# A change to a kernel

A Trainium2 kernel in Tile. Each change is traced through the code before it is run; then its result is given, and at the end why.

## The reference

~~~python
import jax, jax.numpy as jnp
from jax import lax
import numpy as np
D_MODEL = 1024
BATCH = 1
SEQ = 256
DEPTH = 2
MIX_WIDTH = D_MODEL
POOL_WIDTH = MIX_WIDTH // 2
POOL_WINDOWS = (2, 4, 8, 16)
N_POOL_GROUPS = len(POOL_WINDOWS)
POOL_GROUP = POOL_WIDTH // N_POOL_GROUPS
ATTN_WIDTH = MIX_WIDTH - POOL_WIDTH
HEAD_DIM = 64
N_HEADS = ATTN_WIDTH // HEAD_DIM
N_KV_HEADS = 2
GQA_GROUP = N_HEADS // N_KV_HEADS
WINDOW = 128
BLOCK = 128
Q_OFF = POOL_WIDTH
K_OFF = Q_OFF + N_HEADS * HEAD_DIM
V_OFF = K_OFF + N_KV_HEADS * HEAD_DIM
IN_WIDTH = V_OFF + N_KV_HEADS * HEAD_DIM
N_KEYS = 128
N_EXPERTS = N_KEYS * N_KEYS
PEER_HEADS = 8
PEER_TOPK = 16
D_KEY = 256
D_HALF = D_KEY // 2
PEER_CHUNK = 128
RMS_EPS = 1e-6
N_MOD = 6
kernel_name = "hybrid_pool_swa_peer_adaln_trunk"
def rms_norm(x, g):
    xf = x.astype(jnp.float32)
    y = xf * lax.rsqrt(jnp.mean(xf * xf, axis=-1, keepdims=True) + RMS_EPS)
    return (y * g.astype(jnp.float32)).astype(x.dtype)
def alibi_slopes(n_heads):
    return jnp.exp2(-8.0 * jnp.arange(1, n_heads + 1, dtype=jnp.float32) / n_heads)
def multiscale_pool(p, pool_w, pool_scale):
    B, S, _ = p.shape
    pg = p.reshape(B, S, N_POOL_GROUPS, POOL_GROUP)
    cs = jnp.cumsum(pg.astype(jnp.float32), axis=1)
    pos1 = jnp.arange(1, S + 1, dtype=jnp.float32)
    means = []
    for g, w in enumerate(POOL_WINDOWS):
        cg = cs[:, :, g]
        lag = jnp.pad(cg, ((0, 0), (w, 0), (0, 0)))[:, :S]
        means.append((cg - lag) / jnp.minimum(pos1, float(w))[None, :, None])
    pooled = jnp.stack(means, axis=2).astype(p.dtype) - pg
    mixed = jnp.einsum('bsgc,gcd->bsgd', pooled, pool_w)
    return mixed.reshape(B, S, POOL_WIDTH) * pool_scale
def band_blocks(t, nb):
    B = t.shape[0]
    tb = t.reshape(B, nb, BLOCK, N_KV_HEADS, HEAD_DIM)
    prev = jnp.pad(tb, ((0, 0), (1, 0), (0, 0), (0, 0), (0, 0)))[:, :nb]
    return jnp.concatenate([prev, tb], axis=2)
def sliding_window_attention(q, k, v, sinks):
    B, S = q.shape[:2]
    nb = S // BLOCK
    qb = q.reshape(B, nb, BLOCK, N_KV_HEADS, GQA_GROUP, HEAD_DIM)
    kb = band_blocks(k, nb)
    vb = band_blocks(v, nb)
    scores = jnp.einsum('bnqkgd,bnskd->bnkgqs', qb, kb,
                        preferred_element_type=jnp.float32) * (HEAD_DIM ** -0.5)
    qi = jnp.arange(BLOCK)[:, None]
    sj = jnp.arange(2 * BLOCK)[None, :]
    dist = qi + BLOCK - sj
    band_ok = (dist >= 0) & (dist < WINDOW)
    blk = jnp.arange(nb)[:, None, None]
    valid = band_ok[None] & ((blk > 0) | (sj[None] >= BLOCK))
    slopes = alibi_slopes(N_HEADS).reshape(N_KV_HEADS, GQA_GROUP)
    bias = -slopes[:, :, None, None] * dist.astype(jnp.float32)
    scores = jnp.where(valid[None, :, None, None], scores + bias[None, None], -jnp.inf)
    sink = sinks.astype(jnp.float32).reshape(N_KV_HEADS, GQA_GROUP)[None, None, :, :, None, None]
    sink = jnp.broadcast_to(sink, scores.shape[:-1] + (1,))
    probs = jax.nn.softmax(jnp.concatenate([scores, sink], axis=-1), axis=-1)[..., :-1]
    out = jnp.einsum('bnkgqs,bnskd->bnqkgd', probs.astype(v.dtype), vb)
    return out.reshape(B, S, N_HEADS * HEAD_DIM)
def peer_ffn(h, wq, subkeys, u, v):
    B, S, D = h.shape
    T = B * S
    hf = h.reshape(T, D)
    q = (hf @ wq).reshape(T, PEER_HEADS, 2, D_HALF)
    s = jnp.einsum('thpd,pnd->thpn', q, subkeys, preferred_element_type=jnp.float32)
    top_s, top_i = lax.top_k(s, PEER_TOPK)
    cand = top_s[:, :, 0, :, None] + top_s[:, :, 1, None, :]
    best_s, best_j = lax.top_k(cand.reshape(T, PEER_HEADS, PEER_TOPK * PEER_TOPK), PEER_TOPK)
    i1 = jnp.take_along_axis(top_i[:, :, 0], best_j // PEER_TOPK, axis=-1)
    i2 = jnp.take_along_axis(top_i[:, :, 1], best_j % PEER_TOPK, axis=-1)
    expert = (i1 * N_KEYS + i2).reshape(T, PEER_HEADS * PEER_TOPK)
    gate = jax.nn.softmax(best_s, axis=-1).reshape(T, PEER_HEADS * PEER_TOPK).astype(h.dtype)
    nc = T // PEER_CHUNK
    def expert_block(args):
        hc, ec, gc = args
        uc = jnp.take(u, ec, axis=0)
        a = jnp.einsum('cd,ced->ce', hc, uc)
        act = jax.nn.gelu(a, approximate=False) * gc
        vc = jnp.take(v, ec, axis=0)
        return jnp.einsum('ce,ced->cd', act, vc)
    out = lax.map(expert_block, (hf.reshape(nc, PEER_CHUNK, D),
                                 expert.reshape(nc, PEER_CHUNK, -1),
                                 gate.reshape(nc, PEER_CHUNK, -1)))
    return out.reshape(B, S, D)
def setup_inputs(seed: int = 0) -> dict:
    key = jax.random.key(seed)
    ks = jax.random.split(key, 20)
    f32 = jnp.float32
    nrm = lambda k, shape, s: jax.random.normal(k, shape, f32) * s
    return {
        "x": nrm(ks[0], (BATCH, SEQ, D_MODEL), 1.0),
        "c": nrm(ks[1], (BATCH, D_MODEL), 1.0),
        "w_ada": nrm(ks[2], (DEPTH, D_MODEL, N_MOD * D_MODEL), 0.5 * D_MODEL ** -0.5),
        "b_ada": nrm(ks[3], (DEPTH, N_MOD * D_MODEL), 0.02),
        "norm1_g": 1.0 + nrm(ks[4], (DEPTH, D_MODEL), 0.05),
        "norm2_g": 1.0 + nrm(ks[5], (DEPTH, D_MODEL), 0.05),
        "w_in": nrm(ks[6], (DEPTH, D_MODEL, IN_WIDTH), D_MODEL ** -0.5),
        "pool_w": nrm(ks[7], (DEPTH, N_POOL_GROUPS, POOL_GROUP, POOL_GROUP), POOL_GROUP ** -0.5),
        "pool_scale": 1.0 + nrm(ks[8], (DEPTH, POOL_WIDTH), 0.1),
        "q_norm_g": 1.0 + nrm(ks[9], (DEPTH, HEAD_DIM), 0.05),
        "k_norm_g": 1.0 + nrm(ks[10], (DEPTH, HEAD_DIM), 0.05),
        "attn_sinks": nrm(ks[11], (DEPTH, N_HEADS), 0.5),
        "mix_norm_g": 1.0 + nrm(ks[12], (DEPTH, MIX_WIDTH), 0.05),
        "w_out": nrm(ks[13], (DEPTH, MIX_WIDTH, D_MODEL), MIX_WIDTH ** -0.5),
        "peer_wq": nrm(ks[14], (DEPTH, D_MODEL, PEER_HEADS * D_KEY), D_MODEL ** -0.5),
        "peer_subkeys": nrm(ks[15], (DEPTH, 2, N_KEYS, D_HALF), D_HALF ** -0.5),
        "peer_u": nrm(ks[16], (DEPTH, N_EXPERTS, D_MODEL), D_MODEL ** -0.5),
        "peer_v": nrm(ks[17], (DEPTH, N_EXPERTS, D_MODEL), PEER_HEADS ** -0.5),
    }
def reference(x, c, w_ada, b_ada, norm1_g, norm2_g, w_in, pool_w, pool_scale, q_norm_g,
              k_norm_g, attn_sinks, mix_norm_g, w_out, peer_wq, peer_subkeys, peer_u, peer_v):
    B, S, D = x.shape
    cond = jax.nn.silu(c)
    for l in range(DEPTH):
        mod = (cond @ w_ada[l] + b_ada[l])[:, None, :]
        sh1, sc1, g1, sh2, sc2, g2 = jnp.split(mod, N_MOD, axis=-1)
        h = rms_norm(x, norm1_g[l]) * (1.0 + sc1) + sh1
        proj = h @ w_in[l]
        p = proj[..., :Q_OFF]
        q = proj[..., Q_OFF:K_OFF].reshape(B, S, N_HEADS, HEAD_DIM)
        k = proj[..., K_OFF:V_OFF].reshape(B, S, N_KV_HEADS, HEAD_DIM)
        v = proj[..., V_OFF:].reshape(B, S, N_KV_HEADS, HEAD_DIM)
        q = rms_norm(q, q_norm_g[l])
        k = rms_norm(k, k_norm_g[l])
        pool_out = multiscale_pool(p, pool_w[l], pool_scale[l])
        attn_out = sliding_window_attention(q, k, v, attn_sinks[l])
        y = jnp.concatenate([pool_out, attn_out], axis=-1).reshape(B, S, 2, MIX_WIDTH // 2)
        y = rms_norm(y, jnp.ones((MIX_WIDTH // 2,), jnp.float32)).reshape(B, S, MIX_WIDTH) * mix_norm_g[l]
        x = x + g1 * (y @ w_out[l])
        h2 = rms_norm(x, norm2_g[l]) * (1.0 + sc2) + sh2
        x = x + g2 * peer_ffn(h2, peer_wq[l], peer_subkeys[l], peer_u[l], peer_v[l])
    return x
_drawn_inputs = setup_inputs
def setup_inputs(seed=0):
    import zlib
    import numpy as np
    out = dict(_drawn_inputs(seed))
    spreads = {}
    factors = {'norm2_g': 3.08, 'q_norm_g': 5.081, 'k_norm_g': 5.027, 'attn_sinks': 8.0}
    for name, (base, spread) in spreads.items():
        noise = np.random.default_rng([zlib.crc32(name.encode()), seed]).standard_normal(out[name].shape)
        drawn = base * np.exp(spread * noise) if base else spread * noise
        out[name] = __import__('jax').numpy.asarray(drawn.astype(out[name].dtype))
    for name, factor in factors.items():
        out[name] = (out[name] * factor).astype(out[name].dtype)
    return out
~~~

## The kernel

This version passes the check below. Parts that the changes do not touch are left out, as marked.

~~~python
from contextlib import ExitStack
import concourse.bass as bass
import concourse.tile as tile
from concourse import mybir
from concourse._compat import with_exitstack
F32 = mybir.dt.float32
F16 = mybir.dt.float16
I32 = mybir.dt.int32
U16 = mybir.dt.uint16
AF = mybir.ActivationFunctionType
ALU = mybir.AluOpType
AX = mybir.AxisListType
L = 2
D = 1024
T = 256
P = 128
H = 8
EPS = 1e-6
WS = 256.0
VS = 16.0
GS = 16.0
NEG = -3.0e38
NTAIL = 5
NSC = 5
SMALL = 33
WP = 1
AP = 1
XAT = 3
TAT = 10
NCOL = 74
_INS = ["x", "cc", "adar", "win", "wout", "wq", "u", "v", "cols", "brow", "pw", "psc",
        "snk", "skt", "msk", "band", "cst", "iota", "ident16"]
class Arena:
    def __init__(self, ap, lo, hi):
        self.ap, self.at, self.hi = ap, lo, hi
    def f(self, n, dt=F32):
        w = n if dt in (F32, I32) else (n + 1) // 2
        w = (w + 7) // 8 * 8
        assert self.at + w <= self.hi, (self.at, w, self.hi)
        r = self.ap[:, self.at:self.at + w]
        self.at += w
        if dt != F32:
            r = r.bitcast(dt)
        return r[:, :n]
class Stream:
    def __init__(self, nc, items, raw, hl, ahead_dma, ahead_conv):
        self.nc, self.items, self.raw, self.hl = nc, items, raw, hl
        self.ad, self.ac = ahead_dma, ahead_conv
        self.nd = self.ncv = self.at = 0
        self.limit = len(items)
        self.dma_ins = []
        self.rt, self.ct = {}, {}
    def _dma(self, upto):
        while self.nd <= min(upto, len(self.items) - 1):
            if self.items[self.nd][3:]:
                t = self.hl.tile([P, 2048], F16, name="hlt", tag="hl").bitcast(F32)
            else:
                t = self.raw.tile([P, 1024], F32, name="rawt", tag="raw")
            self.dma_ins.append(self.nc.sync.dma_start(t, self.items[self.nd][0]).ins)
            self.rt[self.nd] = t
            self.nd += 1
    def split(self, r, scale, hi, lo, parts=1):
        w = 1024 // parts
        for c in range(0, 1024, w):
            c = slice(c, c + w)
            self.nc.scalar.activation(hi[:, c], r[:, c], AF.Copy, scale=scale)
            self.nc.vector.scalar_tensor_tensor(lo[:, c], in0=r[:, c], scalar=scale, in1=hi[:, c], op0=ALU.mult,
                                                op1=ALU.subtract)
    def _conv(self, upto):
        while self.ncv <= min(upto, self.limit, len(self.items) - 1):
            i = self.ncv
            self._dma(i)
            scale = self.items[i][1]
            if scale is not None:
                t = self.hl.tile([P, 2048], F16, name="hlt", tag="hl")
                hi, lo = t[:, :1024], t[:, 1024:]
                self.split(self.rt.pop(i), scale, hi, lo)
                self.ct[i] = (hi, lo)
            self.ncv += 1
    def get(self, kind):
        i = self.at
        assert self.items[i][2] == kind, (self.items[i][2], kind)
        self._dma(i + self.ad)
        self._conv(i + self.ac)
        self.at += 1
        return self.ct.pop(i) if self.items[i][1] is not None else self.rt.pop(i)
    def advance(self, ahead=None):
        self.limit = len(self.items)
        self._conv(self.at + (self.ac if ahead is None else ahead))
    def kind(self):
        return self.items[self.at][2] if self.at < len(self.items) else None
@with_exitstack
def trunk(ctx, tc, ins, out):
    nc = tc.nc
    act_e, dve, pe = nc.scalar, nc.vector, nc.tensor
    const = ctx.enter_context(tc.tile_pool(name="const", bufs=1))
    raw = ctx.enter_context(tc.tile_pool(name="raw", bufs=5))
    hl = ctx.enter_context(tc.tile_pool(name="hl", bufs=5))
    oh = ctx.enter_context(tc.tile_pool(name="oh", bufs=2))
    small = ctx.enter_context(tc.tile_pool(name="small", bufs=2))
    ps = ctx.enter_context(tc.tile_pool(name="ps", bufs=2, space=bass.MemoryType.PSUM))
    def pmm():
        return ps.tile([P, 512], F32, name="mm", tag="mm", bufs=2)
    def pacc():
        return ps.tile([P, 512], F32, name="acc", tag="acc", bufs=4)
    def pg():
        return ps.tile([P, 512], F32, name="g", tag="g", bufs=2)
    act = const.tile([P, P * T], F32, name="act")
    act3 = act.rearrange("p (i t) -> p i t", t=T)
    HALF = P * T // 2
    PRE = 10 * 1024
    FREE = PRE + 2560
    junk = act[:, PRE + 2048:PRE + 2304].bitcast(F16)
    x_sb = const.tile([P, 2, D], F32, name="x_sb")
    hbuf = const.tile([P, 2, 8, T], F16, name="hbuf")
    hhi, hlo = hbuf[:, 0], hbuf[:, 1]
    cst = const.tile([P, 256], F32, name="cst")
    ident, blk1 = cst[:, :128], cst[:, 128:256]
    id16 = const.tile([P, 128], F16, name="id16")
    iot = const.tile([P, 128, 2], F16, name="iot")
    iot16 = const.tile([P, 16], F16, name="iot16")
    ones = const.tile([P, 128], F32, name="ones")
    cols = const.tile([P, L, NCOL], F32, name="cols")
    cc = const.tile([P, 8], F32, name="cc")
    eps = const.tile([P, 1], F32, name="eps")
    cond = const.tile([P, 8], F32, name="cond")
    mod = const.tile([P, L, 4, 8], F32, name="mod")
    grow1 = const.tile([P, D], F32, name="grow1")
    acc_a = const.tile([P, D], F32, name="acc_a")
    pk = const.tile([P, 4, T], F16, name="pk")
    nc.sync.dma_start(cc, ins["cc"])
    nc.gpsimd.dma_start(cst, ins["cst"])
    nc.gpsimd.dma_start(cols, ins["cols"])
    nc.gpsimd.dma_start(id16, ins["ident16"])
    nc.gpsimd.dma_start(iot, ins["iota"])
    dve.memset(ones, 1.0)
    dve.memset(eps, EPS)
    def conv_items(a, n, s, kind):
        return [(a[j], s, kind) for j in range(n)]
    def spread(main, bg, lo, hi):
        o = list(main[:lo])
        n = hi - lo
        for i in range(n):
            o += bg[i * len(bg) // n:(i + 1) * len(bg) // n]
            o.append(main[lo + i])
        return o + list(main[hi:])
    SH1, SC1, G1, SH2, SC2, G2 = range(6)
    def ada_rows(l, c):
        return conv_items(ins["adar"][l, c], 8, None, ("row", l, c))
    items = []
    items += ada_rows(0, SC1) + ada_rows(0, SH1)
    items += conv_items(ins["win"][0], 10, None, "pre")
    vend = [0, 0]
    late = [t + (True,) for t in ada_rows(0, SC2)]
    items += conv_items(ins["wout"][0], 8, None, "pre")
    for n, t in enumerate(ada_rows(0, G1)):
        items += [t, late[n]] if n < NSC else [t]
    for n, t in enumerate(ada_rows(0, SH2)):
        items += [t, late[n]] if n >= NSC else [t]
    for l in range(L):
        if l == 1:
            items += conv_items(ins["wout"][1], 8, None, "pre")
        items += conv_items(ins["wq"][l], 16, WS, "w")
        uu = conv_items(ins["u"][l], 128, WS, "u")
        vv = conv_items(ins["v"][l], 128, VS, "v")
        if l == 0:
            uu = spread(uu, ada_rows(1, SC1) + ada_rows(1, SH1) + ada_rows(1, SC2), 8, 126)
            pre = conv_items(ins["win"][1], 10, None, "pre")
            vv = spread(vv, ada_rows(0, G2) + ada_rows(1, G1) + ada_rows(1, SH2) + pre, 66, 126)
        else:
            vv = spread(vv, ada_rows(1, G2), 66, 126)
        items += uu + vv
        vend[l] = len(items) - 1
    st = Stream(nc, items, raw, hl, 9, 3)
    st._dma(XAT)
    nc.sync.dma_start(x_sb, ins["x"])
    last = {}
    def rsqrt(out_ap, ss_ap, scale, n):
        v, t, y = (small.tile([P, 24], F32, name=nm, bufs=3)[:, :n] for nm in ("rs_v", "rs_t", "rs_y"))
        act_e.activation(y, ss_ap, AF.Ln, scale=scale, bias=eps)
        dve.tensor_scalar(v, ss_ap, scale, EPS, op0=ALU.mult, op1=ALU.add)
        last["act"] = act_e.activation(y, y, AF.Exp, scale=-0.5).ins
        dve.tensor_tensor(out=t, in0=y, in1=y, op=ALU.mult)
        dve.scalar_tensor_tensor(t, in0=t, scalar=-0.5, in1=v, op0=ALU.mult, op1=ALU.mult)
        dve.scalar_tensor_tensor(out_ap, in0=t, scalar=1.5, in1=y, op0=ALU.add, op1=ALU.mult)
    tabs = [act_e.activation(cond, cc, AF.Silu)]
    def load_exp_tables():
        with tc.issue_after(tabs[-1].ins):
            act_e.preload_act_table_set("natural_log_exp_and_others")
    SLOT = {SC1: 0, SH1: 1, SC2: 2, SH2: 3}
    GAIN = {SC1: 48, SC2: 56}
    def mod_finish(l, c, src, j0, n):
        o = mod[:, l, SLOT[c], j0:j0 + n]
        dve.tensor_tensor(out=o, in0=src, in1=cols[:, l, c * 8 + j0:c * 8 + j0 + n], op=ALU.add)
        if c in GAIN:
            dve.scalar_tensor_tensor(o, in0=o, scalar=1.0, in1=cols[:, l, GAIN[c] + j0:GAIN[c] + j0 + n],
                                     op0=ALU.add, op1=ALU.mult)
    ada_at = {}
    def ada_cols(l, c, acc, pt):
        for j in range(8):
            pe.matmul(pt[:, j:j + 1], lhsT=acc[:, j * 128:(j + 1) * 128], rhs=ones[:, 0:1], start=True,
                      stop=True)
        mod_finish(l, c, pt[:, 0:8], 0, 8)
    def ada_step(psum, dst=None, acc=None, pool=False, parts=1):
        acc = acc_a if acc is None else acc
        kind = st.kind()
        _, l, c = kind
        wt = st.get(kind)
        k = ada_at.get((l, c), 0)
        ada_at[(l, c)] = k + 1
        sc = cond[:, k:k + 1]
        row = c not in SLOT
        if k == 0 and row:
            nc.gpsimd.memset(acc, 0.0)
            nc.gpsimd.dma_start(acc[0:1, :], ins["brow"][l, 0 if c == G1 else 1])
        if pool:
            t = acc if k == 0 and not row else wt
            act_e.activation(t, wt, AF.Copy, scale=sc)
            if t is not acc:
                nc.gpsimd.tensor_tensor(out=acc, in0=acc, in1=t, op=ALU.add)
        elif k == 0 and not row:
            dve.tensor_scalar_mul(acc, wt, sc)
        else:
            for o in range(0, 1024, 1024 // parts):
                o = slice(o, o + 1024 // parts)
                last["ada"] = dve.scalar_tensor_tensor(acc[:, o], in0=wt[:, o], scalar=sc, in1=acc[:, o],
                                                       op0=ALU.mult, op1=ALU.add).ins
        if k < 7:
            return
        if not row:
            if psum is not None:
                ada_cols(l, c, acc, psum())
            return
        g = dst[c]
        for h in range(2):
            pt = psum()
            s = slice(h * 512, (h + 1) * 512)
            pe.matmul(pt, lhsT=ones, rhs=acc[:, s], start=True, stop=True)
            act_e.activation(g[:, s], pt, AF.Copy, scale=GROW[c])
    GROW = {G1: 1.0 / WS, G2: 1.0 / (VS * GS)}
    def mm_u(pt, w, hi, lo):
        wh, wl = (a.rearrange("p (k c) -> p k c", k=8) for a in w)
        n = 0
        for k in range(8):
            for a, b in ((wh, hi), (wh, lo), (wl, hi)):
                pe.matmul(pt, lhsT=a[:, k], rhs=b[:, k], start=n == 0, stop=n == 23)
                n += 1
    def mm_v(acc, w, ahi, alo, first, end):
        wh, wl = w
        for n, (a, b) in enumerate(((ahi, wh), (ahi, wl), (alo, wh))):
            for h in range(2):
                last["mm"] = pe.matmul(acc[h], lhsT=a, rhs=b[:, h * 512:(h + 1) * 512], start=first and n == 0,
                                       stop=end and n == 2).ins
    def residual(acc, grow, tmp, tt):
        for h in range(2):
            s = slice(h * 512, (h + 1) * 512)
            dve.tensor_tensor(out=tmp[h], in0=acc[h], in1=grow[:, s], op=ALU.mult)
            dve.tensor_tensor(out=x_sb[:, tt, s], in0=x_sb[:, tt, s], in1=tmp[h], op=ALU.add)
    def diag(tt, r):
        dg = act[:, PRE + 2304 + tt * 128:PRE + 2304 + tt * 128 + 128]
        last["dve"] = dve.tensor_scalar_mul(dg, ident, r).ins
        return dg
    def transposes(pts, src, r, ks, tt):
        dg = diag(tt, r)
        for n, k in enumerate(ks):
            o = (n % 2) * 256 + tt * 128
            pe.matmul(pts[n // 2][:, o:o + 128], lhsT=src[:, tt, k * 128:(k + 1) * 128], rhs=dg, start=True,
                      stop=True)
    class Norm:
        def __init__(self):
            self.pts = [[pmm(), pg()] for _ in range(2)]
            self.second = None
        def factors(self, tt):
            ss, s2, r = (small.tile([P, n], F32, name=nm) for n, nm in ((2, "n_ss"), (1, "n_s2"), (1, "n_r")))
            for h in range(2):
                act_e.activation(junk, x_sb[:, tt, h * 512:(h + 1) * 512], AF.Square,
                                 accum_out=ss[:, h:h + 1])
            dve.tensor_tensor(out=s2, in0=ss[:, 0:1], in1=ss[:, 1:2], op=ALU.add)
            rsqrt(r, s2, 1.0 / D, 1)
            return r
        def turn(self, tt, r):
            dg = diag(tt, r)
            for k in range(8):
                pe.matmul(self.pts[tt][k // 4][:, k % 4 * 128:k % 4 * 128 + 128],
                          lhsT=x_sb[:, tt, k * 128:(k + 1) * 128], rhs=dg, start=True, stop=True)
        def begin(self, product, accs, grow, tmp, extra=None):
            product(0)
            residual(accs[0], grow, tmp, 0)
            r = self.factors(0)
            product(1)
            self.banks = [pacc(), pacc()]
            with tc.issue_after(last["mm"]):
                self.turn(0, r)
                if extra is not None:
                    extra(self.banks[0])
            self.second = lambda: residual(accs[1], grow, tmp, 1)
        def affine(self, tts, hf, gcol, scol):
            ts = slice(tts[0] * 128, tts[-1] * 128 + 128)
            w = 128 * len(tts)
            for kp in range(4):
                f = hf[kp % 2][:, 2 * ts.start:2 * ts.stop]
                for kk in range(2):
                    k = kp * 2 + kk
                    for n, tt in enumerate(tts):
                        act_e.activation(f[:, kk * w + n * 128:kk * w + n * 128 + 128],
                                         self.pts[tt][k // 4][:, k % 4 * 128:k % 4 * 128 + 128],
                                         AF.Identity, scale=gcol[:, k:k + 1], bias=scol[:, k:k + 1])
                f3 = f.rearrange("p (k t) -> p k t", k=2)
                dve.tensor_copy(hhi[:, kp * 2:kp * 2 + 2, ts], f3)
                last["h"] = dve.tensor_tensor(out=hlo[:, kp * 2:kp * 2 + 2, ts], in0=f3,
                                              in1=hhi[:, kp * 2:kp * 2 + 2, ts], op=ALU.subtract).ins
        def products(self, ws, q, tts):
            o = q * 256
            ts = slice(tts[0] * 128, tts[-1] * 128 + 128)
            for k in range(8):
                for pt, w in zip(self.banks, ws[2 * q:2 * q + 2]):
                    wh, wl = (a.rearrange("p (k c) -> p k c", k=8) for a in w)
                    for n, (a, b) in enumerate(((wh, hhi), (wh, hlo), (wl, hhi))):
                        pe.matmul(pt[:, o + ts.start:o + ts.stop], lhsT=a[:, k], rhs=b[:, k, ts],
                                  start=k + n == 0, stop=k == 7 and n == 2)
        def finish(self, hf, gcol, scol, ws):
            if self.second is None:
                self.affine((0, 1), hf, gcol, scol)
                for q in range(2):
                    self.products(ws, q, (0, 1))
            else:
                self.second()
                self.affine((0,), hf, gcol, scol)
                self.products(ws, 0, (0,))
                self.turn(1, self.factors(1))
                self.products(ws, 1, (0,))
                self.affine((1,), hf, gcol, scol)
                for q in range(2):
                    self.products(ws, q, (1,))
            return [self.banks[c % 2][:, c // 2 * 256:c // 2 * 256 + 256] for c in range(4)]
    pre = []
    def take_pre(n, slot, parts=1):
        for o in range(slot, slot + n):
            h2 = act[:, o * 1024:o * 1024 + 1024].bitcast(F16)
            pre.append((h2[:, :1024], h2[:, 1024:]))
            st.split(st.get("pre"), WS, *pre[-1], parts)
    def mixer(l, norm):
        a = Arena(act, FREE, P * T)
        tmp = [act[:, PRE + 1024 + h * 512:PRE + 1536 + h * 512] for h in range(2)]
        msk = a.f(H * 256).rearrange("p (h s) -> p h s", h=H)
        pw = a.f(512)
        psc = a.f(512)
        snk = a.f(8)
        band = a.f(4 * 3 * 128).rearrange("p (g b t) -> p g b t", g=4, b=3)
        nsnk = a.f(8)
        def small_loads():
            nc.sync.dma_start(pw, ins["pw"][l])
            nc.sync.dma_start(snk, ins["snk"][l])
            nc.sync.dma_start(msk, ins["msk"])
            nc.sync.dma_start(band, ins["band"])
            nc.sync.dma_start(psc, ins["psc"][l])
            dve.tensor_scalar_mul(nsnk, snk, -1.0)
        gk = a.f(1)
        sq = a.f(5 * T).rearrange("p (c t) -> p c t", c=5)
        kraw, kT, vT, vt = a.f(T), a.f(T), a.f(T), a.f(T)
        qT = a.f(4 * T).rearrange("p (c t) -> p c t", c=4)
        A = a.f(256).rearrange("p (t k d) -> p t k d", t=2, k=2)
        rqk = a.f(20)
        y = a.f(2 * D).rearrange("p (t d) -> p t d", t=2)
        PT = [sq[:, 0:4].rearrange("p c t -> p (c t)").rearrange("p (j q) -> p j q", q=128),
              a.f(16 * 128).rearrange("p (j q) -> p j q", q=128)]
        S = [a.f(H * (128 + 128 * n)).rearrange("p (h s) -> p h s", h=H) for n in range(2)]
        mx = [a.f(8) for _ in range(2)]
        den = [a.f(8) for _ in range(2)]
        esk = [a.f(8) for _ in range(2)]
        pT = a.f(4 * T).rearrange("p (g t) -> p g t", g=4)
        z = [a.f(512) for _ in range(2)]
        yss = [a.f(2) for _ in range(2)]
        junk2 = a.f(512, F16)
        hf = [a.f(512) for _ in range(2)]
        if l == 0:
            norm = Norm()
            rs = [norm.factors(tt) for tt in range(2)]
            for n in range(TAT):
                ada_step(None, None, acc_a if n < 8 else grow1)
            with tc.issue_after(last["ada"]):
                ada_cols(0, SC1, acc_a, pacc())
                for tt in range(2):
                    norm.turn(tt, rs[tt])
            for _ in range(16 - TAT):
                ada_step(None, None, grow1)
            take_pre(2, 0)
            ada_cols(0, SH1, grow1, pacc())
            norm.banks = [pacc(), pacc()]
            st._dma(SMALL)
            with tc.issue_after(st.dma_ins[SMALL]):
                small_loads()
        else:
            small_loads()
        if l == 0:
            with tc.issue_after(last["ada"]):
                take_pre(2, 2)
        first = norm.finish(hf, mod[:, l, 0], mod[:, l, 1], [pre.pop(0) for _ in range(4)])
        with tc.issue_after(last["dve"]):
            dve.tensor_tensor(out=gk, in0=cols[:, l, 72:73], in1=cols[:, l, 73:74], op=ALU.mult)
            dve.tensor_scalar_mul(gk, gk, 0.125 / WS)
            if l == 0:
                dve.tensor_copy(iot16, iot[:, 0:16, 0])
        if l == 0:
            take_pre(6, 4)
        else:
            st.limit = st.at + 7
        take_pre(4, 0, WP)
        def tile():
            return pre.pop(0)
        def chunk(name):
            pt = pmm()[:, :T]
            mm_u(pt, tile(), hhi, hlo)
            return pt
        qss = pg()
        def sums(c):
            for tt in range(2):
                pe.matmul(qss[:, tt * 10 + c * 2:tt * 10 + c * 2 + 2], lhsT=sq[:, c, tt * 128:tt * 128 + 128],
                          rhs=blk1[:, 0:128:64], start=True, stop=True)
        pt, ptv = first[:2]
        act_e.activation(sq[:, 0], pt, AF.Square, scale=1.0 / WS)
        act_e.activation(kraw, pt, AF.Copy, scale=gk)
        act_e.activation(vT, ptv, AF.Copy, scale=1.0 / WS)
        sums(0)
        for c in range(4):
            pt = first[2 + c] if c < 2 else chunk(f"q{c}")
            act_e.activation(sq[:, 1 + c], pt, AF.Square, scale=1.0 / WS)
            dve.tensor_scalar_mul(qT[:, c], pt, 1.0 / WS)
            if c:
                sums(c)
        pp = {0: chunk("p0")}
        sums(4)
        rsqrt(rqk, qss[:, 0:20], 1.0 / 64, 20)
        dve.tensor_copy(A, rqk.rearrange("p (t c) -> p t c", t=2)[:, :, 0:2].unsqueeze(3).to_broadcast(
            [P, 2, 2, 64]))
        pt = pg()
        for tt in range(2):
            pe.matmul(pt[:, tt * 128:tt * 128 + 128], lhsT=A[:, tt].rearrange("p k d -> p (k d)"), rhs=ident,
                      start=True, stop=True)
        dve.tensor_tensor(out=kT, in0=kraw, in1=pt[:, :T], op=ALU.mult)
        pt = pg()
        for tt in range(2):
            pe.transpose(pt[:, tt * 128:tt * 128 + 128], vT[:, tt * 128:tt * 128 + 128], ident)
        act_e.copy(vt, pt[:, :T])
        def scores(n):
            w = 128 + 128 * n
            for hp in range(4):
                pt = pacc()
                for hh in range(2):
                    h = hp * 2 + hh
                    j, c = h // 4, h % 4
                    rows = slice(j * 64, j * 64 + 64)
                    pe.matmul(pt[:, hh * 256:hh * 256 + w], lhsT=qT[rows, c, n * 128:n * 128 + 128],
                              rhs=kT[rows, 0:w], start=True, stop=True)
                for hh in range(2):
                    h = hp * 2 + hh
                    i = n * 10 + (1 + h % 4) * 2 + h // 4
                    dve.scalar_tensor_tensor(S[n][:, h], in0=pt[:, hh * 256:hh * 256 + w],
                                             scalar=rqk[:, i:i + 1], in1=msk[:, h, 256 - w:256],
                                             op0=ALU.mult, op1=ALU.add)
                if hp % 2:
                    hs = slice(hp * 2 - 2, hp * 2 + 2)
                    dve.tensor_reduce(out=mx[n][:, hs], in_=S[n][:, hs], axis=AX.X, op=ALU.max)
                    dve.scalar_tensor_tensor(mx[n][:, hs], in0=mx[n][:, hs], scalar=-1.0, in1=nsnk[:, hs],
                                             op0=ALU.mult, op1=ALU.min)
                    for h in range(hp * 2 - 2, hp * 2 + 2):
                        act_e.activation(S[n][:, h], S[n][:, h], AF.Exp, bias=mx[n][:, h:h + 1],
                                         accum_out=den[n][:, h:h + 1])
            dve.tensor_tensor(out=esk[n], in0=snk, in1=mx[n], op=ALU.add)
            act_e.activation(esk[n], esk[n], AF.Exp)
            dve.tensor_tensor(out=den[n], in0=den[n], in1=esk[n], op=ALU.add)
            dve.reciprocal(den[n], den[n])
        def apply(n):
            m = 1 + n
            for q4 in range(2 * m):
                pt = pg()
                for e in range(4):
                    jj = q4 * 4 + e
                    h, s = jj // m, jj % m
                    pe.transpose(pt[:, e * 128:e * 128 + 128], S[n][:, h, s * 128:s * 128 + 128], ident)
                dst = PT[n][:, q4 * 4:q4 * 4 + 4].rearrange("p j q -> p (j q)")
                if q4 == 1:
                    act_e.copy(dst, pt)
                else:
                    dve.tensor_copy(dst, pt)
            o = pg()
            for h in range(H):
                j = h // 4
                for s in range(m):
                    pe.matmul(o[:, h * 64:h * 64 + 64], lhsT=PT[n][:, h * m + s],
                              rhs=vt[:, s * 128 + j * 64:s * 128 + j * 64 + 64], start=s == 0,
                              stop=s == m - 1)
            dve.tensor_tensor(out=y[:, n, 512:1024].rearrange("p (h d) -> p h d", h=H),
                              in0=o.rearrange("p (h d) -> p h d", h=H),
                              in1=den[n].unsqueeze(2).to_broadcast([P, H, 64]), op=ALU.mult)
            act_e.activation(junk, y[:, n, 512:1024], AF.Square, accum_out=yss[1][:, n:n + 1])
        def pool_chunk(g):
            pt = pp[g] if g in pp else chunk(f"p{g}")
            act_e.activation(pT[:, g], pt, AF.Copy, scale=1.0 / WS)
        scores(0)
        pool_chunk(0)
        pool_chunk(1)
        scores(1)
        pool_chunk(2)
        apply(0)
        pool_chunk(3)
        def y_half(h):
            pts = [pmm(), pg()]
            ks = range(4 * h, 4 * h + 4)
            for tt in range(2):
                r = small.tile([P, 1], F32, name="y_r")
                rsqrt(r, yss[h][:, tt:tt + 1], 1.0 / 512, 1)
                transposes(pts, y, r, ks, tt)
            for n in range(2):
                f = hf[n]
                for kk in range(2):
                    k = 4 * h + 2 * n + kk
                    act_e.activation(f[:, kk * 256:(kk + 1) * 256], pts[n][:, kk * 256:(kk + 1) * 256], AF.Copy,
                                     scale=cols[:, l, 64 + k:65 + k])
                f3 = f.rearrange("p (k t) -> p k t", t=T)
                ks = slice(4 * h + 2 * n, 4 * h + 2 * n + 2)
                dve.tensor_copy(hhi[:, ks], f3)
                last["y"] = dve.tensor_tensor(out=hlo[:, ks], in0=f3, in1=hhi[:, ks], op=ALU.subtract).ins
        apply(1)
        with tc.high_priority():
            for tt in range(2):
                pt = pacc()
                for g in range(4):
                    pe.matmul(pt[:, g * 128:g * 128 + 128], lhsT=pT[:, g, tt * 128:tt * 128 + 128],
                              rhs=pw[:, g * 128:g * 128 + 128], start=True, stop=True)
                if tt:
                    act_e.copy(z[tt], pt)
                else:
                    dve.tensor_copy(z[tt], pt)
            for tt in range(2):
                pt = pacc()
                for g in range(4):
                    gs = slice(g * 128, g * 128 + 128)
                    if tt == 0:
                        pe.matmul(pt[:, gs], lhsT=band[:, g, 0], rhs=z[0][:, gs], start=True, stop=True)
                    else:
                        pe.matmul(pt[:, gs], lhsT=band[:, g, 1], rhs=z[0][:, gs], start=True, stop=False)
                        pe.matmul(pt[:, gs], lhsT=band[:, g, 2], rhs=z[1][:, gs], start=False, stop=True)
                dve.tensor_tensor(out=y[:, tt, 0:512], in0=pt, in1=psc, op=ALU.mult)
                act_e.activation(junk2, y[:, tt, 0:512], AF.Square, accum_out=yss[0][:, tt:tt + 1])
            y_half(0)
        y_half(1)
        take_pre(4, 4, WP)
        if l == 0:
            acch = act[:, PRE:PRE + 1024]
            while isinstance(st.kind(), tuple):
                if st.kind()[2] == G1:
                    ada_step(pmm, {G1: grow1}, grow1, True)
                elif st.kind()[2] == SH2:
                    with tc.issue_after(last["y"]):
                        ada_step(None, None, acch, False, AP)
                else:
                    ada_step(None, None, None, False, AP)
        accs = [[pacc() for _ in range(2)] for _ in range(2)]
        tok = [slice(0, 128), slice(128, 256)]
        for k in range(4):
            w = pre.pop(0)
            for tt in range(2):
                mm_v(accs[tt], w, hhi[:, k, tok[tt]], hlo[:, k, tok[tt]], k == 0, False)
        ws = [pre.pop(0) for _ in range(4)]
        st.advance(4)
        def rest(tt):
            for k in range(4, 8):
                mm_v(accs[tt], ws[k - 4], hhi[:, k, tok[tt]], hlo[:, k, tok[tt]], False, k == 7)
        def extra(pt):
            ada_cols(0, SH2, acch, pt[:, 0:8])
            ada_cols(0, SC2, acc_a, pt[:, 8:16])
        norm = Norm()
        norm.begin(rest, accs, grow1, tmp, extra if l == 0 else None)
        st.limit = st.at + 4
        first = norm.finish(hf, mod[:, l, 2], mod[:, l, 3], [st.get("w") for _ in range(4)])
        st.advance()
        return first
    def peer(l, first):
        a = Arena(act, HALF, P * T)
        skt = a.f(256).rearrange("p (s n) -> p s n", s=2)
        nc.gpsimd.dma_start(skt, ins["skt"][l])
        sc = [a.f(16 * 128).rearrange("p (j n) -> p j n", j=16) for _ in range(2)]
        qj = [a.f(T) for _ in range(3)]
        tmp = [a.f(128) for _ in range(2)]
        V = [a.f(256).rearrange("p (j r) -> p j r", j=16) for _ in range(2)]
        I = [a.f(256, U16).rearrange("p (j r) -> p j r", j=16) for _ in range(2)]
        def top16(vals, idx, src, t):
            dve.max(vals[:, 0:8], src)
            dve.max_index(idx[:, 0:8], vals[:, 0:8], src)
            dve.match_replace(out=t, in_to_replace=vals[:, 0:8], in_values=src, imm_value=NEG)
            dve.max(vals[:, 8:16], t)
            dve.max_index(idx[:, 8:16], vals[:, 8:16], t)
        def picks():
            If = [a.f(256, F16).rearrange("p (j r) -> p j r", j=16) for _ in range(2)]
            cand = a.f(8 * 112).rearrange("p (h m) -> p h m", h=8)
            B = a.f(256).rearrange("p (h r) -> p h r", h=16)
            J = a.f(256, U16).rearrange("p (h r) -> p h r", h=16)
# ... lines 599 to 673 left out
        NPICK = 32 + 2 * 9 + 4 + 2 * 7
        def gates():
            for r in range(2):
                for t0 in range(0, T, 8):
                    pv = [pk[:, q, t0:t0 + 8].rearrange("p (c t) -> p c t", t=2).unsqueeze(2)
                          for q in range(4)]
                    lt = oh.tile([P, 4, 128, 2], F16, name="lt")
                    rt = oh.tile([P, 4, 64, 2], F16, name="rt", bufs=1)
                    rh = oh.tile([P, 4, 64, 2], F16, name="rh")
                    rl = oh.tile([P, 4, 64, 2], F16, name="rl")
# ... lines 684 to 705 left out
        def key_scores(j):
            nonlocal sps
            if j % 4 == 0:
                sps = [pacc(), pacc()]
            for tt in range(2):
                pe.matmul(sps[tt][:, (j % 4) * 128:(j % 4) * 128 + 128],
                          lhsT=qs[j][:, tt * 128:tt * 128 + 128], rhs=skt[:, j % 2], start=True, stop=True)
            if j % 4 == 3:
                for tt in range(2):
                    act_e.copy(sc[tt][:, j - 3:j + 1].rearrange("p j n -> p (j n)"), sps[tt])
# ... lines 716 to 763 left out
            def mm(tt, i=i, w=w, ahi=ahi, alo=alo):
                s = slice(i % 2 * T + tt * 128, i % 2 * T + tt * 128 + 128)
                mm_v(accs[tt], w, ahi[:, s], alo[:, s], i == 0, i == 127)
# ... lines 767 to 774 left out
        def rest(tt):
            for mm in tail:
                mm(tt)
# ... lines 778 to 782 left out
        for tt in range(2):
# ... lines 784 to 788 left out
    norm = None
    load_exp_tables()
    for l in range(L):
        norm = peer(l, mixer(l, norm))
    assert st.kind() is None
def layout(inputs):
# ... lines 795 to 797 left out
    def u_like(w):
        n = w.shape[2] // 128
        return c(w.reshape(L, 8, 128, n, 128).transpose(0, 3, 2, 1, 4).reshape(L, n, 128, 1024))
    def colform(b):
        return b.reshape(L, -1, 128).transpose(2, 0, 1)
# ... lines 803 to 816 left out
    r["cols"] = c(np.concatenate(
        [colform(f["b_ada"]), colform(f["norm1_g"]), colform(f["norm2_g"]), colform(f["mix_norm_g"]),
         colform(np.tile(f["q_norm_g"], (1, 2))), colform(np.tile(f["k_norm_g"], (1, 2)))], axis=2))
# ... lines 820 to 835 left out
        win = 2 << g
# ... lines 837 to 842 left out
def kernel(**inputs):
# ... lines 844 to 849 left out
    for name in _INS:
        a = laid[name]
        arrays[f"in_{name}_dram"] = a
        args[name] = nc.dram_tensor(f"in_{name}_dram", a.shape, mybir.dt.from_np(a.dtype),
                                    kind="ExternalInput").ap()
    out = nc.dram_tensor("out_0_dram", (T, D), F32, kind="ExternalOutput").ap()
# ... lines 856 to 860 left out
~~~

## The check

Each version is built for the chip and then run in the instruction-level simulator with its race detector on. The run must end, and the outputs must be finite and agree with the reference within bounds. A version can fail by a data race, a semaphore race, a deadlock, NaN or inf, wrong values, a read of memory that it has not written, or a refusal by the build. The simulator fills memory that was never written with NaN and refuses most reads of bytes that still belong to an earlier tile. Tile gives a tile its slot at its first write; tiles of one tag take their slots in the order in which the code first writes them, while other ready work may be reordered; a deadlock over slots is found when the kernel is built.

## Change 1, to the kernel above

~~~diff
--- before.py
+++ after.py
@@ -148,8 +148,8 @@
     def ada_rows(l, c):
         return conv_items(ins["adar"][l, c], 8, None, ("row", l, c))
     items = []
-    items += ada_rows(0, SC1) + ada_rows(0, SH1)
-    items += conv_items(ins["win"][0], 10, None, "pre")
+    win = conv_items(ins["win"][0], 10, None, "pre")
+    items += ada_rows(0, SC1) + win[:4] + ada_rows(0, SH1) + win[4:]
     vend = [0, 0]
     late = [t + (True,) for t in ada_rows(0, SC2)]
     items += conv_items(ins["wout"][0], 8, None, "pre")
@@ -304,7 +304,8 @@
                     for n, tt in enumerate(tts):
                         act_e.activation(f[:, kk * w + n * 128:kk * w + n * 128 + 128],
                                          self.pts[tt][k // 4][:, k % 4 * 128:k % 4 * 128 + 128],
-                                         AF.Identity, scale=gcol[:, k:k + 1], bias=scol[:, k:k + 1])
+                                         AF.Identity, scale=gcol[:, k:k + 1],
+                                         bias=0.0 if scol is None else scol[:, k:k + 1])
                 f3 = f.rearrange("p (k t) -> p k t", k=2)
                 dve.tensor_copy(hhi[:, kp * 2:kp * 2 + 2, ts], f3)
                 last["h"] = dve.tensor_tensor(out=hlo[:, kp * 2:kp * 2 + 2, ts], in0=f3,
@@ -355,7 +356,8 @@
             nc.sync.dma_start(band, ins["band"])
             nc.sync.dma_start(psc, ins["psc"][l])
             dve.tensor_scalar_mul(nsnk, snk, -1.0)
-        gk = a.f(1)
+        gk, sbk, sb = a.f(1), a.f(1), a.f(10)
+        shi, slo = a.f(8, F16), a.f(8, F16)
         sq = a.f(5 * T).rearrange("p (c t) -> p c t", c=5)
         kraw, kT, vT, vt = a.f(T), a.f(T), a.f(T), a.f(T)
         qT = a.f(4 * T).rearrange("p (c t) -> p c t", c=4)
@@ -376,26 +378,27 @@
         if l == 0:
             norm = Norm()
             rs = [norm.factors(tt) for tt in range(2)]
-            for n in range(TAT):
-                ada_step(None, None, acc_a if n < 8 else grow1)
-            with tc.issue_after(last["ada"]):
-                ada_cols(0, SC1, acc_a, pacc())
-                for tt in range(2):
-                    norm.turn(tt, rs[tt])
-            for _ in range(16 - TAT):
-                ada_step(None, None, grow1)
-            take_pre(2, 0)
-            ada_cols(0, SH1, grow1, pacc())
+            for n in range(8):
+                ada_step(None, None, acc_a)
+                if n == XAT:
+                    for tt in range(2):
+                        norm.turn(tt, rs[tt])
+            ada_cols(0, SC1, acc_a, pacc())
+            take_pre(4, 0)
             norm.banks = [pacc(), pacc()]
             st._dma(SMALL)
             with tc.issue_after(st.dma_ins[SMALL]):
                 small_loads()
         else:
             small_loads()
+        w4 = [pre.pop(0) for _ in range(4)]
+        first = norm.finish(hf, mod[:, l, 0], mod[:, l, 1] if l else None, w4)
         if l == 0:
-            with tc.issue_after(last["ada"]):
-                take_pre(2, 2)
-        first = norm.finish(hf, mod[:, l, 0], mod[:, l, 1], [pre.pop(0) for _ in range(4)])
+            for _ in range(8):
+                ada_step(None, None, grow1)
+            ada_cols(0, SH1, grow1, pacc())
+            dve.tensor_copy(shi, mod[:, l, 1])
+            dve.tensor_tensor(out=slo, in0=mod[:, l, 1], in1=shi, op=ALU.subtract)
         with tc.issue_after(last["dve"]):
             dve.tensor_tensor(out=gk, in0=cols[:, l, 72:73], in1=cols[:, l, 73:74], op=ALU.mult)
             dve.tensor_scalar_mul(gk, gk, 0.125 / WS)
@@ -405,30 +408,49 @@
             take_pre(6, 4)
         else:
             st.limit = st.at + 7
-        take_pre(4, 0, WP)
         def tile():
             return pre.pop(0)
-        def chunk(name):
+        def shift(c, w):
+            if l:
+                return
+            pt = pacc()
+            for i, (wh, wl) in enumerate(w):
+                n = 0
+                for k in range(8):
+                    ks = slice(k * 128, k * 128 + 128)
+                    for a_, b_ in ((wh, shi), (wh, slo), (wl, shi)):
+                        pe.matmul(pt[:, i:i + 1], lhsT=a_[:, ks], rhs=b_[:, k:k + 1], start=n == 0, stop=n == 23)
+                        n += 1
+            dve.tensor_scalar_mul(sb[:, c:c + len(w)], pt[:, 0:len(w)], 1.0 / WS)
+            if c == 0:
+                dve.tensor_tensor(out=sbk, in0=pt[:, 0:1], in1=gk, op=ALU.mult)
+        def bias(c):
+            return 0.0 if l else sb[:, c:c + 1]
+        def chunk(c):
             pt = pmm()[:, :T]
-            mm_u(pt, tile(), hhi, hlo)
+            w = tile()
+            mm_u(pt, w, hhi, hlo)
+            shift(c, [w])
             return pt
         qss = pg()
+        shift(0, w4)
+        take_pre(4, 0, WP)
         def sums(c):
             for tt in range(2):
                 pe.matmul(qss[:, tt * 10 + c * 2:tt * 10 + c * 2 + 2], lhsT=sq[:, c, tt * 128:tt * 128 + 128],
                           rhs=blk1[:, 0:128:64], start=True, stop=True)
         pt, ptv = first[:2]
-        act_e.activation(sq[:, 0], pt, AF.Square, scale=1.0 / WS)
-        act_e.activation(kraw, pt, AF.Copy, scale=gk)
-        act_e.activation(vT, ptv, AF.Copy, scale=1.0 / WS)
+        act_e.activation(sq[:, 0], pt, AF.Square, scale=1.0 / WS, bias=bias(0))
+        act_e.activation(kraw, pt, AF.Identity, scale=gk, bias=0.0 if l else sbk)
+        act_e.activation(vT, ptv, AF.Identity, scale=1.0 / WS, bias=bias(1))
         sums(0)
         for c in range(4):
-            pt = first[2 + c] if c < 2 else chunk(f"q{c}")
-            act_e.activation(sq[:, 1 + c], pt, AF.Square, scale=1.0 / WS)
-            dve.tensor_scalar_mul(qT[:, c], pt, 1.0 / WS)
+            pt = first[2 + c] if c < 2 else chunk(2 + c)
+            act_e.activation(sq[:, 1 + c], pt, AF.Square, scale=1.0 / WS, bias=bias(2 + c))
+            dve.tensor_scalar(qT[:, c], pt, 1.0 / WS, bias(2 + c), op0=ALU.mult, op1=ALU.add)
             if c:
                 sums(c)
-        pp = {0: chunk("p0")}
+        pp = {0: chunk(6)}
         sums(4)
         rsqrt(rqk, qss[:, 0:20], 1.0 / 64, 20)
         dve.tensor_copy(A, rqk.rearrange("p (t c) -> p t c", t=2)[:, :, 0:2].unsqueeze(3).to_broadcast(
@@ -495,8 +517,8 @@
                               in1=den[n].unsqueeze(2).to_broadcast([P, H, 64]), op=ALU.mult)
             act_e.activation(junk, y[:, n, 512:1024], AF.Square, accum_out=yss[1][:, n:n + 1])
         def pool_chunk(g):
-            pt = pp[g] if g in pp else chunk(f"p{g}")
-            act_e.activation(pT[:, g], pt, AF.Copy, scale=1.0 / WS)
+            pt = pp[g] if g in pp else chunk(6 + g)
+            act_e.activation(pT[:, g], pt, AF.Identity, scale=1.0 / WS, bias=bias(6 + g))
         scores(0)
         pool_chunk(0)
         pool_chunk(1)
~~~

### Trace

1. Hunks in order.
 - `items`: the order becomes SC1 (0-7), win 0-3 (8-11), SH1 (12-19), win 4-9 (20-25), through tag "raw" (5 slots).
 - `affine`: a bias of 0.0 when `scol` is None.
 - Arena: new `sbk`, `sb`, `shi`, `slo`.
 - Mixer start, l=0: eight SC1 steps, `norm.turn` at n==3, `take_pre(4, 0)`, `finish` with no shift; then SH1 into `grow1` and the fp16 split into `shi`/`slo`.
 - New `shift` (tag "acc", 4 banks), `bias`, integer argument to `chunk`; `take_pre(4, 0, WP)` moves below `shift(0, w4)`.
 - k, v, q and p evacuations gain a bias, and Copy becomes Identity.

2. Does the stream hand out what each caller asserts? With l=0, eight `ada_step` calls take items 0-7, `take_pre(4, 0)` takes 8-11 of kind "pre", eight more steps take 12-19 of kind ("row",0,SH1), `take_pre(6, 4)` takes 20-25, and `take_pre(4, 0, WP)` takes wout 26-29. `assert self.items[i][2] == kind` holds throughout. Items from 26 on keep their numbers, so `SMALL` = 33 is still the last wout tile. `ada_at` is keyed by (l, c), so the inserted win items do not disturb k.

3. Can the raw slots block? Item 33 needs the slot of item 28, which is freed by the third split of `take_pre(4, 0, WP)`. That split writes act slot 2 and must follow the reads of w4[2] in `products` and `shift`. Those need SC1, SH1 and `gk`, all from items 0-19 or from `cols`; none needs `pw`, `snk`, `msk` or `band`, which queue behind DMA 33. The Vector instruction for `nsnk` is traced early and waits for `snk`; `issue_after` on a sync instruction holds only sync instructions, and ready Vector work may be placed ahead of it. No cycle of data dependencies goes through `nsnk`, as its first reader is `scores`.

4. Is `w4` overwritten before `shift` reads it? `w4` lies in act slots 0-3. The code now reads `shift(0, w4)` and only then `take_pre(4, 0, WP)`, so each write to slots 0-3 is a tracked write after read. `pre` is empty after the four pops at l=0; it then gets win 4-9 and wout 0-3, so `tile()` gives q2, q3, p0-p3 and leaves wout for later. At l=1 `shift` returns at once and the same first four tiles are popped as before.

5. Acc banks. First writes at l=0 come in the order SC1 columns, banks[0], banks[1], SH1 columns, shift(0), shift(4), shift(5), shift(6), then `scores`. The fifth tile takes the SC1 bank, freed by `mod_finish`; the sixth can take the SH1 bank, whose `mod_finish` comes before `shi`. banks[0] and banks[1] end with `first[2]` and `first[3]`, whose readers need only `sb` columns 0-3, from shift(0). The later shift tiles are released by a single read into `sb`, and each scores tile by its two Vector reads. `Norm()` still holds both "mm" and both "g" banks until `affine`; `qss` and the chunks are first written after it. No waiting cycle appears.

6. Accumulation in the shift bank. For i=0..3, 24 matmuls run into column i with `start=n == 0`. By the Trainium skill's PSUM page, a first matmul clears the written-bits of the whole bank but not its data, so an interleaved second group would break the first. Could column 1 start while column 0 waits for `slo`? Two TensorE accesses to one bank keep queue order in the dependency tracking, so the code's order holds: column 0 finishes n=23 before column 1 starts. The finished columns keep their data. The later one-column tiles are single groups.

7. Layout and scale of the bias. `wh[:, k*128:k*128+128]` is the slice that `mm_u` views as `a[:, k]`; `shi[:, k:k+1]` is channel k*128+p, as `ada_cols` writes column j from `acc[:, j*128:...]`. The products wh·shi, wh·slo and wl·shi give WS times the projected shift; dividing by WS gives `sb`. Matmul N=1 writes fp32 to a column, and both operands are fp16.
 - k: `gk` times PSUM plus `sbk`, with `sbk` = shift PSUM times `gk`; `gk` is written earlier and already holds 0.125/WS.
 - Square: (PSUM/WS + sb)², the shifted q or k.
 - Indices: w4 fills 0-3 (k, v, q0, q1), `chunk(2 + c)` fills 4 and 5, `chunk(6)` and `chunk(6 + g)` fill 6-9. Each is written before its reader within 10 columns.

8. Does removing the shift from `h` change other readers? At l=0 the no-shift `hhi`/`hlo` go only to `products` and `mm_u`, ten tiles in all, and each gets its bias. `y_half` rewrites both buffers afterwards. `norm2` uses `mod[:, l, 3]` as before.

9. Operand rules. The Trainium skill's ScalarE page gives func(scale·in + bias), with each of scale and bias an immediate or a [P,1] operand, so Identity and Square with these are legal; Identity was in use in `affine`. The Vector `tensor_scalar` mixes an immediate with a [P,1] fp32 scalar and has one PSUM input. `sbk` has one PSUM input and one SBUF input. All start on partition 0.

10. Space. To `nsnk` the arena reaches word 17424; `gk` 8, `sbk` 8, `sb` 16, `shi` 8, `slo` 8 give 17472. Then sq 1280, k/v 1024, qT 1024, A 256, rqk 24, y 2048, PT 2048, S 3072, statistics 48, pT 1024, z 1024, yss 16, junk2 256, hf 1024 reach 31640 words = 126560 of 131072 bytes. The assert holds.

11. Lost ordering blocks. The removed `issue_after(last["ada"])` around the SC1 columns and turns only steered order; `turn` reads `x_sb` and `dg`, whose writers are traced before it. `last["dve"]` is set by `diag` before use. `grow1` is read by the SH1 `ada_cols` before G1's memset, a tracked reuse.

12. Weighing: no fault stands. The riskiest new access is the read of `w4` in `shift` against the reuse of slots 0-3, closed by `take_pre(4, 0, WP)` standing below `shift(0, w4)`; next come the four groups in one bank, closed by TensorE's queue order. What remains open is the scheduler's treatment of the early `nsnk`. The forecast is a pass.

Verdict before the run: it passes the check (chance of passing: 88 in 100).

### Result

The version passed the check.

## Why change 1 passed

A near version gave wrong values:

~~~text
output 0 (1, 256, 1024): relative error 2.644e-01 (under 2e-2 is asked for); farthest at (0, 163, 450): 3.687657356262207 for 0.9226258993148804
~~~

From that version to this one:

~~~diff
--- before.py
+++ after.py
@@ -409,5 +409,4 @@
         else:
             st.limit = st.at + 7
-        take_pre(4, 0, WP)
         def tile():
             return pre.pop(0)
@@ -436,4 +435,5 @@
         qss = pg()
         shift(0, w4)
+        take_pre(4, 0, WP)
         def sums(c):
             for tt in range(2):
~~~

The easiest place to break is the reuse of `act` slots 0-3. `take_pre(4, 0)` fills them with the first four `win` tiles, and `w4` holds views of those bytes, not copies. At l=0 the change gives `w4` a second reader after `norm.finish`: `shift(0, w4)` multiplies the tiles by `shi` and `slo`. `take_pre(4, 0, WP)` later writes the first four `wout` tiles into the same slots.

The code decides the case: Tile orders accesses as they are traced, so a read traced after an overwrite is ordered behind it and gets the new bytes. In the passing version `shift(0, w4)` stands first, and the `wout` splits must wait for its matmuls.

The near version has `take_pre(4, 0, WP)` before it. `shift` then forms `sb` columns 0-3 and `sbk` from `wout`: the shift terms of k, v and the first two q chunks. All bytes are written and every access is ordered, so the run stays finite and free of races. The message reports just that, a relative error of 2.644e-01. It names no buffer, but the two versions differ only in the place of this one call. Chunks 4 to 9 take their bias from slots 4-9 and stay right.

The trace in hindsight. The forecast was right. Step 4 decided it: it asked whether `w4` is overwritten before `shift` reads it and closed that with the order of the two calls, the very order in which the near version differs. The recount gives 17424 and 17472 words, 31640 words or 126560 of 131072 bytes, and items 8-11 and 26-29, as stated. Step 11 leaves out the second removed block, `issue_after(last["ada"])` around `take_pre(2, 2)`; its order, too, was for steering only. Step 3 rested partly on the scheduler's freedom to place Vector work ahead of the early `nsnk`; the pass shows that this build and run meet no deadlock there. It settles nothing about a chip, which was not run.

To carry over. When a change gives views of a hand-managed buffer a later reader, find the next write to those slots and check that the reader is traced before it; Tile's ordering keeps such accesses free of races but does not keep the old bytes.
